# Transformer layer with attention, retention and product-key expert lookup

A Trainium2 kernel in raw Bass, and a series of changes to it. Each change is traced through the code, then its result is given.

The kernel normalises 256 token rows and 16 meta rows, projects them through `w_in`, runs attention and retention heads, applies `w_out`, normalises again, and adds a product-key expert layer before a final normalisation. The sync engine streams weights through four `w_raw` buffers. The scalar engine rounds each weight into `w_hi`, the gpsimd or vector engine forms the remainder `w_lo`, and the tensor engine accumulates the products in PSUM. The gains and biases of the first two normalisations share the buffer `gb`, while those of the last one go to `gb_last`. Explicit semaphores order the engines: `ln_part` counts normalised column groups, `hot_used` counts one-hot fills consumed, and `gb_in` counts gain and bias DMAs.

## The inputs

The reference program's inputs, by name, type and shape:

~~~text
x: float32 [1, 256, 2048]
meta_tokens: float32 [16, 2048]
ln_in_g: float32 [2048]
ln_in_b: float32 [2048]
w_in: float32 [1, 2048, 5376]
att_sinks: float32 [1, 16]
w_out: float32 [1, 2048, 2048]
ln_mix_g: float32 [1, 2048]
ln_mix_b: float32 [1, 2048]
peer_wq: float32 [1, 2048, 2048]
peer_subkeys: float32 [1, 8, 2, 128, 128]
peer_u: float32 [1, 16384, 2048]
peer_v: float32 [1, 16384, 2048]
ln_ffn_g: float32 [1, 2048]
ln_ffn_b: float32 [1, 2048]
~~~

## The kernel

This version passes the check below. Parts that the changes do not touch are left out, as marked.

~~~python
import math
from contextlib import ExitStack
import concourse.bass as bass
from concourse import mybir
F32 = mybir.dt.float32
F32R = mybir.dt.float32r
U32 = mybir.dt.uint32
ALU = mybir.AluOpType
ACT = mybir.ActivationFunctionType
AX = mybir.AxisListType
P = 128
D = 2048
KC = D // P
META = 16
TILES = 2
TOK = TILES * P
KEYS = META + TOK
GCOLS = 512
QK = 2
LOADS = KC // QK
LATE = 3 * LOADS // 4
NRAW, NSPLIT = 4, 6
STAGES = 3
AQ_HEADS, AHD = 16, 64
RET_HEADS, RHD = 4, 256
COL_AK = AQ_HEADS * AHD
COL_RET = COL_AK + 4 * AHD
LN_EPS = 1e-5
ALPHA = 2.0 ** 0.25
NEG = -1e30
NORM_TILES = (TILES, 1, TILES, TILES)
PH, TOPK, NKEY = 8, 16, 128
PICKS = PH * TOPK
PARTS = PH
SLOTS = (8, 4)
OCT = 8
TURNS = TOPK // OCT
GROUP = 4
PAIR = GROUP // 2
BANKS = 4
GRID_BANKS = 2
ROUNDS = P // (BANKS * GROUP)
FILLS = BANKS * 2
POOL_FILLS = (3, 7)
HOT_SLOTS = 3
V_RAW, V_SPLIT = 4, 2
C_ROPE_A = 0
C_ROPE_R = C_ROPE_A + 3 * 64
C_MASK = C_ROPE_R + 3 * 256
C_DECAY = C_MASK + 144 + 256
C_END = C_DECAY + RET_HEADS * 2 * TOK
def projection_groups():
    groups = [("aq", 0, 512, (0, 1)), ("aq", 512, 512, (0, 1)), ("akv", COL_AK, 256, (0, 1, 2))]
    width = RET_HEADS * RHD
    for pair in range(2):
        for n, kind in enumerate(("rq", "rk", "rv", "rg")):
            groups.append((kind, COL_RET + n * width + pair * 512, 512,
                           (0, 1) if kind in ("rq", "rg") else (0, 1, 2)))
    return groups
GROUPS = projection_groups()
# ... lines 61 to 85 left out
SCHED = schedule()
# ... lines 87 to 99 left out
        def tile(key, engines):
            self.unit[key] = len(self.readers)
            self.readers.append(tuple(engines))
# ... lines 103 to 140 left out
PLAN = Plan()
def build(nc, x, meta, ln_in_g, ln_in_b, w_in, sinks, w_out, ln_mix_g, ln_mix_b, wq, subkeys,
          peer_u, peer_v, ln_ffn_g, ln_ffn_b, consts, ident_c, iota_c, out):
    with ExitStack() as ctx:
        sem = lambda name: ctx.enter_context(nc.semaphore(name))
        def at(name, shape, offset, dt=F32):
            return nc.alloc_sbuf_tensor_at(name, [P] + shape, dt, offset=offset)
        small = lambda name, shape, dt=F32: ctx.enter_context(nc.sbuf_tensor(name, [P] + shape, dt))
# ... lines 149 to 161 left out
        KB = 1024
# ... lines 163 to 205 left out
        U = [at(f"U{i}", [D], r) for i, r in enumerate((r_tail, r_tail + 8 * KB, r_hT, r_hT + 8 * KB)
# ... lines 207 to 213 left out
        dots = at("dots", [TILES * PICKS], r_hT + 16 * KB)
        v_raw = [at(f"v_raw{i}", [D], r) for i, r in enumerate((r_work, r_qT, r_tail, r_tail + 8 * KB))]
        v_hi = [at(f"v_hi{i}", [D], r, F32R) for i, r in enumerate((r_hT, r_stream))]
        v_lo = [at(f"v_lo{i}", [D], r + 8 * KB, F32R) for i, r in enumerate((r_hT, r_stream))]
        g_hi = at("g_hi", [V_SPLIT, TOK], r_tail + 16 * KB, F32R)
        g_lo = at("g_lo", [V_SPLIT, TOK], r_tail + 18 * KB, F32R)
        gb_last = at("gb_last", [2, D], r_rest)
        result = at("result", [TILES, D], r_rest + 16 * KB)
        h_saved = nc.dram_tensor("h_saved", (TOK, D), F32, kind="Internal").ap()
        def psum(name, dt=F32):
            return ctx.enter_context(nc.psum_tensor(name, [P, 512], dt))
        pj = [psum(f"pj{i}") for i in range(4)]
        tb = [psum(f"tb{i}") for i in range(2)]
        db = [psum(f"db{i}") for i in range(2)]
        consts_in = sem("consts_in")
        x_in = [sem(f"x_in{i}") for i in range(3)]
        gb_in = sem("gb_in")
        raw_in = [sem(f"raw_in{i}") for i in range(NRAW)]
        hi_done = sem("hi_done")
        lo_done = {"pool": sem("lo_done_pool"), "dve": sem("lo_done_dve")}
        w_used = sem("w_used")
        saved, back = sem("saved"), sem("back")
        tables_in = sem("tables_in")
        pj_full = sem("pj_full")
        pj_read = {"dve": sem("pj_read_dve"), "act": sem("pj_read_act")}
        t_full, t_hi = sem("t_full"), sem("t_hi")
        t_read = {"dve": sem("t_read_dve"), "act": sem("t_read_act")}
        d_full, d_read = sem("d_full"), sem("d_read")
        stage_full = sem("stage_full")
        dve_step = sem("dve_step")
        act_step = sem("act_step")
        norm_var, norm_sd = sem("norm_var"), sem("norm_sd")
        ln_part, ln_done = sem("ln_part"), sem("ln_done")
        soft_max, soft_exp, soft_prob = sem("soft_max"), sem("soft_exp"), sem("soft_prob")
        ret_gated = sem("ret_gated")
        gate_ready, keys_taken = sem("gate_ready"), sem("keys_taken")
        gvar, gsd = sem("gvar"), sem("gsd")
        picks_ready = sem("picks_ready")
        fexp_in, fexp_out = sem("fexp_in"), sem("fexp_out")
        def rope_tab(kind, b, n):
            half = AHD // 2 if kind[0] == "a" else RHD // 2
            o = (C_ROPE_A if kind[0] == "a" else C_ROPE_R) + b * 2 * half
            return consts_sb[0:n, o:o + half], consts_sb[0:n, o + half:o + 2 * half]
        mask = [consts_sb[:, C_MASK:C_MASK + 144], consts_sb[:, C_MASK + 144:C_MASK + 400]]
        decay = consts_sb[:, C_DECAY:C_END].rearrange("p (h m q) -> p h m q", h=RET_HEADS, m=2)
        rows = lambda b: META if b == 2 else P
        spots = {0: (0, P), 1: (P, TOK), 2: (TOK, KEYS)}
        keyspots = {2: (0, META), 0: (META, META + P), 1: (META + P, KEYS)}
        lo = [0, META]
        nkeys = [META + P, TOK]
        loads = [(w_in, c0, n, q) for _, c0, n, _ in GROUPS for q in range(LOADS)]
        loads += [(src, g * GCOLS, GCOLS, q) for src in (w_out, wq) for g in range(4) for q in range(LOADS)]
        first_out = len(GROUPS) * LOADS
        first_wq = first_out + 4 * LOADS
        last_unit = [PLAN.unit[("proj", g, GROUPS[g][3][-1])] for g in range(len(GROUPS))]
        last_unit += [PLAN.unit[(kind, g, b)] for kind, b in (("out", 1), ("pq", 3)) for g in range(4)]
        def wait_used(eng, n):
            group, q = divmod(n, LOADS)
            if q == LOADS - 1:
                eng.wait_ge(pj_full, last_unit[group] + 1)
            else:
                eng.wait_ge(w_used, group * (LOADS - 1) + q + 1)
        def lo_by(n):
            return "dve" if n >= first_out + 2 * LOADS - 2 else "pool"
        def wait_split(eng, n):
            eng.wait_ge(lo_done[lo_by(n)], sum(lo_by(m) == lo_by(n) for m in range(n + 1)))
        def split_rest(eng, n):
            cols = loads[n][2]
            eng.tensor_tensor(w_lo[:, n % NSPLIT, :, 0:cols], w_raw[:, n % NRAW, :, 0:cols],
                              w_hi[:, n % NSPLIT, :, 0:cols].bitcast(F32), ALU.subtract).then_inc(lo_done[lo_by(n)], 1)
        def wait_t_read(eng, t):
            last, count = PLAN.t_read[t]
            eng.wait_ge(t_read[last], count)
# ... lines 287 to 298 left out
        v_added = sem("v_added")
        v_rounded, v_split, v_used = sem("v_rounded"), sem("v_split"), sem("v_used")
        out_done = sem("out_done")
        acc = [tb + db, pj]
        by_key = lambda n: qT[:, n, :].rearrange("p (m k) -> p m k", m=16)
        sv, si, sif = by_key(0), by_key(1).bitcast(U32), by_key(2)
        fv = qT[:, 3, 0:PICKS].rearrange("p (m k) -> p m k", m=8)
        fi = qT[:, 3, PICKS:].bitcast(U32).rearrange("p (m k) -> p m k", m=8)
        by_half = lambda n: qT[:, n, :].rearrange("p (s m k) -> p s m k", s=2, m=8)
        fab, fabf = by_half(4).bitcast(U32), by_half(5)
        block = ctx.enter_context(nc.Block())
        @block.sync
        def _(sp):
            sp.dma_start(h[:, 0, :], x[0:P, :]).then_inc(x_in[0], 16)
            sp.dma_start(h[:, 1, :], x[P:TOK, :]).then_inc(x_in[1], 16)
            sp.dma_start(gb[:, 0, :], ln_in_g.partition_broadcast(P)).then_inc(gb_in, 16)
            sp.dma_start(gb[:, 1, :], ln_in_b.partition_broadcast(P)).then_inc(gb_in, 16)
            sp.dma_start(ident[:, :], ident_c).then_inc(consts_in, 16)
            sp.dma_start(xm, meta).then_inc(x_in[2], 16)
            sp.dma_start(iota[:, :], iota_c).then_inc(consts_in, 16)
            sp.dma_start(sink[:, :], sinks.partition_broadcast(P)).then_inc(consts_in, 16)
            for n, (src, c0, cols, q) in enumerate(loads):
                if n >= NRAW:
                    wait_split(sp, n - NRAW)
                sp.dma_start(w_raw[:, n % NRAW, :, 0:cols],
                             src[q * QK * P:(q + 1) * QK * P, c0:c0 + cols]
                             .rearrange("(k p) c -> p k c", p=P)).then_inc(raw_in[n % NRAW], 16)
                if n == NRAW + NSPLIT - 1:
                    sp.wait_ge(ln_part, 4 * TILES)
                    sp.wait_ge(ln_done, 1)
                    sp.dma_start(consts_sb[:, :], consts).then_inc(tables_in, 16)
                    for tile in range(TILES):
                        sp.dma_start(h_saved[tile * P:(tile + 1) * P, :], h[:, tile, :]).then_inc(saved, 16)
                if n == first_out + LATE + NSPLIT - 1:
# ... lines 333 to 335 left out
                    for tile in range(TILES):
                        sp.dma_start(h[:, tile, :], h_saved[tile * P:(tile + 1) * P, :]).then_inc(back, 16)
                    sp.dma_start(gb[:, 0, :], ln_mix_g.partition_broadcast(P)).then_inc(gb_in, 16)
                    sp.dma_start(gb[:, 1, :], ln_mix_b.partition_broadcast(P)).then_inc(gb_in, 16)
                if n > first_wq and (n % LOADS == 0 or n == len(loads) - 1):
                    sub = (n - first_wq) // LOADS - (n % LOADS == 0)
# ... lines 342 to 346 left out
            def load_chunk(c, k):
                sp.dma_start(v_raw[k][:, :], peer_v[bass.ts(c, P), :]).then_inc(v_in[k], 16)
            for k in range(V_RAW):
# ... lines 350 to 353 left out
                if k == 3:
                    sp.wait_ge(hot_used, 2 + TILES * ROUNDS * FILLS)
                load_chunk(k, k)
            for first, end in ((1, 16), (16, NKEY // V_RAW)):
# ... lines 358 to 361 left out
                if first == 1:
                    sp.wait_ge(v_split, 16)
                    sp.dma_start(gb_last[:, 0, :], ln_ffn_g.partition_broadcast(P)).then_inc(gb_in, 16)
                    sp.dma_start(gb_last[:, 1, :], ln_ffn_b.partition_broadcast(P)).then_inc(gb_in, 16)
            for tile in range(TILES):
                for half in range(2):
                    cols = slice(half * D // 2, (half + 1) * D // 2)
                    sp.wait_ge(ln_part, 4 * (2 * TILES + tile) + 2 * half + 2)
                    sp.dma_start(out[tile * P:(tile + 1) * P, cols], result[:, tile, cols]).then_inc(out_done, 16)
            sp.wait_ge(out_done, 32 * TILES)
        @block.tensor
        def _(pe):
            def unit_bank(u):
                if u >= 4:
                    for e, n in PLAN.freed[u - 4].items():
                        pe.wait_ge(pj_read[e], n)
                return pj[u % 4]
            def t_bank(t):
                if t >= 2:
                    wait_t_read(pe, t - 2)
                return tb[t % 2]
            def d_bank(d):
                if d >= 2:
                    pe.wait_ge(d_read, d - 1)
                return db[d % 2]
            def product(units, group, q0, q1, lhs, rows_of, cols, ready=None):
                for q in range(q0, q1):
                    n = group * LOADS + q
# ... lines 390 to 406 left out
            for job in SCHED:
# ... lines 408 to 448 left out
                elif kind == "attS":
                    _, g, tile = job
                    if (g, tile) == (0, 0):
                        wait_t_read(pe, PLAN.t[("rope", 2, 2)][0])
                    for i, d in enumerate(PLAN.d[job]):
                        bank = d_bank(d)
# ... lines 455 to 467 left out
                    def pv(pair):
                        wait_t_read(pe, PLAN.t[job][pair])
                        for e in range(2):
                            o = out_bank[64 * e:64 * e + 64, pair * P:(pair + 1) * P]
                            nc.tensor.matmul(o, av[0:n0, 2 if tile == 0 else 0, 64 * g:64 * g + 64],
                                             pT[0:n0, pair % 2, 2 * e, :], start=True, stop=False)
                            last = nc.tensor.matmul(o, av[:, tile, 64 * g:64 * g + 64],
                                                    pT[:, pair % 2, 2 * e + 1, :], start=False, stop=True)
                        return last
# ... lines 477 to 492 left out
                elif kind == "retS":
                    hd = job[1]
                    c = 2 * (hd % 2)
                    d0, d1 = PLAN.d[job]
                    wait_t_read(pe, PLAN.t[("rope", 4 if hd < 2 else 8, 2)][0])
                    bank = d_bank(d0)
                    for k in range(2):
# ... lines 500 to 578 left out
            for e in ("act", "dve"):
                pe.wait_ge(t_read[e], max(n for last, n in PLAN.t_read if last == e))
            pe.wait_ge(d_read, sum(map(len, PLAN.d.values())))
            pe.wait_ge(pj_read["act"], PLAN.freed[-1]["act"])
            def seed(tile, c):
                return nc.tensor.matmul(acc[tile][c][:, :], alphaI[:, :], h[:, tile, c * 512:(c + 1) * 512],
                                        start=True, stop=False, skip_group_check=True)
            for tile in range(TILES):
# ... lines 587 to 600 left out
                with pe.Fori(0, ROUNDS) as i:
                    r = i + tile * ROUNDS
                    for b in range(BANKS):
                        pe.wait_ge(grid_read, r * BANKS + b + 1)
                        bank = pj[b % GRID_BANKS]
                        for f in range(2):
                            g = 2 * b + f
                            if tile == 0:
                                pe.wait_ge(hot_full[0], i * FILLS + g + 1)
                                src = hot[0][f]
                            elif g in POOL_FILLS:
                                m = POOL_FILLS.index(g)
                                pe.wait_ge(hot_full[0], i * len(POOL_FILLS) + (ROUNDS * FILLS + m + 1))
                                src = hot[0][m]
                            else:
                                m = sum(x not in POOL_FILLS for x in range(g))
                                pe.wait_ge(hot_full[1], i * (FILLS - len(POOL_FILLS)) + m + 1)
                                src = hot[1][m % HOT_SLOTS]
                            for j in range(PAIR):
# ... lines 620 to 627 left out
            def chunk(c, k):
                pe.wait_ge(v_split, c + 1)
                for tile in range(TILES):
                    cols = slice(tile * P, (tile + 1) * P)
                    for n in range(4):
                        d = slice(n * 512, (n + 1) * 512)
                        for g, v in ((g_hi, v_hi), (g_hi, v_lo), (g_lo, v_hi)):
                            last = nc.tensor.matmul(acc[tile][n][:, :], g[:, k, cols], v[k][:, d],
                                                    start=False, stop=False, skip_group_check=True)
                    last.then_inc(v_added if tile == 0 else v_used, 1)
# ... lines 638 to 641 left out
        def _(act):
            steps = [0]
            def link(ins):
                steps[0] += 1
                ins.then_inc(act_step, 1)
                act.wait_ge(act_step, steps[0])
            def norm_sqrt(n):
                act.wait_ge(norm_var, n + 1)
                sd = rstd[:, 0, 0:NORM_TILES[n]]
                nc.scalar.activation(sd, sd, ACT.Sqrt).then_inc(norm_sd, 1)
            def gate_exp(tile):
                act.wait_ge(fexp_in, (tile + 1) * PARTS)
                nc.scalar.activation(gates[:, tile, :], gates[:, tile, :], ACT.Exp).then_inc(fexp_out, 1)
            rounded = [0]
            def round_weights(until):
                for n in range(rounded[0], min(until, len(loads))):
                    act.wait_ge(raw_in[n % NRAW], 16 * (n // NRAW + 1))
                    if n >= NSPLIT:
                        wait_used(act, n - NSPLIT)
                    cols = loads[n][2]
                    nc.scalar.copy(w_hi[:, n % NSPLIT, :, 0:cols], w_raw[:, n % NRAW, :, 0:cols]).then_inc(hi_done, 1)
                    rounded[0] = n + 1
            for job in SCHED:
# ... lines 665 to 689 left out
                elif kind == "rope":
# ... lines 691 to 702 left out
                    dst = {"aq": lambda: qT[:, 4 * g:4 * g + 4, b * P:(b + 1) * P],
                           "akv": lambda: kT[:, :, k0:k1],
                           "rq": lambda: rqT[:, :, b * P:(b + 1) * P],
                           "rk": lambda: rkT[:, :, k0:k1]}[gk]()
                    nc.scalar.copy(dst, src).then_inc(t_read["act"], 1)
                elif kind == "copy":
                    _, g, b = job
# ... lines 710 to 716 left out
                    if GROUPS[g][0] == "akv":
                        act.wait_ge(pj_read["dve"], PLAN.freed[u]["dve"])
                        nc.scalar.copy(av[0:n, b, :], pj[u % 4][0:n, P:2 * P]).then_inc(pj_read["act"], 1)
                    elif GROUPS[g][0] == "rv":
                        nc.scalar.copy(rv[0:n, b, :], pj[u % 4][0:n, :]).then_inc(pj_read["act"], 1)
                    else:
                        nc.scalar.activation(rg[:, b, :], pj[u % 4][:, :], ACT.Silu).then_inc(pj_read["act"], 1)
                elif kind == "attS":
                    _, g, tile = job
# ... lines 726 to 731 left out
                elif kind == "attO":
                    _, g, tile = job
                    n0 = META if tile == 0 else P
                    for pair, t in enumerate(PLAN.t[job]):
# ... lines 736 to 738 left out
                        if tile == 0:
                            nc.scalar.copy(dst[0:META, :, 0, :], src[0:META, :, 0, :])
                            nc.scalar.copy(dst[:, :, 1, :], src[:, :, 1, :]).then_inc(t_read["act"], 1)
                        else:
                            nc.scalar.copy(dst, src).then_inc(t_read["act"], 1)
                elif kind == "retO":
                    act.wait_ge(gvar, job[1] + 1)
# ... lines 746 to 758 left out
                elif kind == "pq":
                    for b in range(4):
                        u = PLAN.unit[("pq", job[1], b)]
                        act.wait_ge(pj_full, u + 1)
                        nc.scalar.copy(pqT[:, 4 * job[1] + b, :], pj[u % 4][:, 0:TOK]).then_inc(pj_read["act"], 1)
                elif kind == "ps":
                    _, tile, b = job
                    if (tile, b) == (1, 0):
                        act.wait_ge(keys_taken, PARTS)
                    u = PLAN.unit[job]
                    act.wait_ge(pj_full, u + 1)
                    nc.scalar.copy(work[:, b * 512:(b + 1) * 512], pj[u % 4][:, :]).then_inc(pj_read["act"], 1)
            def turn_over(tile):
                act.wait_ge(u_free, SLOTS[0] + (tile + 1) * PICKS)
                d = dots[:, tile * PICKS:(tile + 1) * PICKS]
                nc.scalar.activation(d, d, ACT.Gelu).then_inc(gelus, 1)
                act.wait_ge(weights_t, tile + 1)
                nc.scalar.copy(turned[:, :, :], acc[0][1][:, 0:3 * P].rearrange("p (s t) -> p s t", s=3)
                               ).then_inc(turned_ready, 1)
            def copy_grids(r, tile, first):
                for b in range(BANKS):
                    act.wait_ge(hot_used, 2 + r * FILLS + 2 * b + 2)
                    nc.scalar.copy(grid[:, :, bass.ds(first + b * GROUP, GROUP)].rearrange("p a t -> p t a"),
                                   pj[b % GRID_BANKS][:, :].rearrange("p (t a) -> p t a", t=GROUP)).then_inc(grid_read, 1)
            gate_exp(0)
            turn_over(0)
            for r in range(ROUNDS):
                if r == ROUNDS - 2:
                    gate_exp(1)
                copy_grids(r, 0, r * BANKS * GROUP)
            def round_rows(k, loaded, used=None):
                act.wait_ge(v_in[k], loaded * 16)
                if used is not None:
                    act.wait_ge(v_used, used)
                nc.scalar.copy(v_hi[k % V_SPLIT][:, :], v_raw[k][:, :]).then_inc(v_rounded, 1)
            def round_grid(c, k):
                nc.scalar.copy(g_hi[:, k % V_SPLIT, :], grid[:, bass.ds(c, 1), :].rearrange("p a t -> p (a t)")
                               ).then_inc(g_rounded, 1)
# ... lines 797 to 813 left out
        def link(ins):
            dve_steps[0] += 1
            ins.then_inc(dve_step, 1)
            nc.vector.wait_ge(dve_step, dve_steps[0])
        def take_lot(eng, lot_, taken, r, i):
            eng.tensor_copy(lot_[:, :, :], turned[:, :, bass.ts(i, BANKS * GROUP)]).then_inc(taken, 1)
            eng.wait_ge(taken, r + 1)
        def fill_hot(eng, lot_, rows_, f, tokens, done):
            for j in tokens:
                one = lambda s: lot_[:, s, f * PAIR + j:f * PAIR + j + 1]
                eng.tensor_scalar(rows_[:, 0, j, :], iota[:, :], one(0), None, ALU.is_equal)
                last = eng.tensor_scalar(rows_[:, 1, j, :], iota[:, :], one(1), one(2), ALU.is_equal, ALU.mult)
            if tokens[-1] == PAIR - 1:
                last.then_inc(done, 1)
        def norm_rows(number, n=P):
            tiles = slice(0, NORM_TILES[number])
            for tile in range(NORM_TILES[number]):
                last = nc.vector.bn_aggr(mv[0:n, tile, :], stats[0:n, tile, :, :].rearrange("p a b -> p (a b)"))
            link(last)
            if n < P:
                link(nc.vector.memset(rstd[:, 0, tiles], 1.0))
            nc.vector.tensor_scalar_add(rstd[0:n, 0, tiles], mv[0:n, tiles, 1], LN_EPS).then_inc(norm_var, 1)
            nc.vector.wait_ge(norm_sd, number + 1)
            link(nc.vector.reciprocal(rstd[0:n, 1, tiles], rstd[0:n, 0, tiles]))
        def norm_columns(parts, gain_bias, done):
            for dst, src, n, tile, cols in parts:
                last = nc.vector.scalar_tensor_tensor(out=dst, in0=src, scalar=mv[0:n, tile, 0:1],
                                                      in1=gain_bias[0:n, 0, cols], op0=ALU.subtract, op1=ALU.mult)
            link(last)
            for dst, src, n, tile, cols in parts:
                nc.vector.scalar_tensor_tensor(out=dst, in0=dst, scalar=rstd[0:n, 1, tile:tile + 1],
                                               in1=gain_bias[0:n, 1, cols], op0=ALU.mult, op1=ALU.add).then_inc(done, 1)
        @block.vector
        def _(dve):
            def best_keys(tile, part):
# ... lines 849 to 852 left out
                def step(f):
                    for s, m in enumerate(ms):
                        last = f(s, m)
                    link(last)
# ... lines 857 to 861 left out
                both = slice(2 * part, 2 * part + 2)
                nc.vector.tensor_copy(sif[:, both, :], si[:, both, :]).then_inc(keys_taken, 1)
            def picks(tile, part):
                dve.wait_ge(keys_taken, tile * PARTS + part + 1)
                m, m0 = part, 2 * part
                a, b = sv[:, m0, :], sv[:, m0 + 1, :]
# ... lines 868 to 884 left out
                link(nc.vector.tensor_tensor(e, fabf[:, :, m, :].unsqueeze(3).to_broadcast(every),
                                             iota[:, 0:TOPK].unsqueeze(1).unsqueeze(1).to_broadcast(every), ALU.is_equal))
                link(nc.vector.tensor_tensor(e, e, sif[:, m0:m0 + 2, :].unsqueeze(2).to_broadcast(every), ALU.mult))
                sub = halves[:, tile, :, m * TOPK:(m + 1) * TOPK]
                link(nc.vector.reduce_sum(sub, e, AX.X))
                nc.vector.scalar_tensor_tensor(out=by_pick(ids[:, tile, :])[:, m, :], in0=sub[:, 0, :],
                                               scalar=float(NKEY), in1=sub[:, 1, :],
                                               op0=ALU.mult, op1=ALU.add).then_inc(picks_ready, 1)
            by_pick = lambda t: t.rearrange("p (m k) -> p m k", m=PH)
            def norm_gates(tile):
                dve.wait_ge(fexp_out, tile + 1)
                gv = by_pick(gates[:, tile, :])
                link(nc.vector.reduce_sum(gsum[:, 0, :], gv, AX.X))
                link(nc.vector.reciprocal(gsum[:, 1, :], gsum[:, 0, :]))
                link(nc.vector.tensor_tensor(gv, gv, gsum[:, 1, :].unsqueeze(2).to_broadcast([P, PH, TOPK]), ALU.mult))
            def rope(src, dst, heads, half, cos, sin, n, twice):
                r = lambda a: a[0:n, 0:heads * 2 * half].rearrange("p (a s c) -> p a s c", a=heads, s=2)
                bc = lambda tab: tab.unsqueeze(1).unsqueeze(1).to_broadcast([n, heads, 2, half])
                a, b = r(ropeA), r(ropeB)
                s4 = src.rearrange("p (a s c) -> p a s c", a=heads, s=2)
                nc.vector.tensor_tensor(a, s4, bc(cos), ALU.mult)
                ins = nc.vector.tensor_tensor(b, s4, bc(sin), ALU.mult)
                ins.then_inc(pj_read["dve"], 1)
                return a, b
            def ln_rest(t, part, src):
                dve.wait_ge(t_hi, PLAN.t_split[t] + 1)
                nc.vector.tensor_tensor(hT_lo[part], src, hT[part].bitcast(F32), ALU.subtract).then_inc(t_read["dve"], 1)
            split = [0]
            def split_weights(until):
                for n in range(split[0], min(until, len(loads))):
                    if lo_by(n) == "dve":
                        dve.wait_ge(hi_done, n + 1)
                        split_rest(nc.vector, n)
                    split[0] = n + 1
            for job in SCHED:
                kind = job[0]
                if kind == "out":
                    split_weights((len(GROUPS) + job[1]) * LOADS + job[3] + NSPLIT)
                elif kind == "pq":
                    split_weights((len(GROUPS) + 4 + job[1] + 1) * LOADS + NSPLIT)
                if kind == "ln" and job[1] == "meta":
                    t = PLAN.t[job][0]
                    part = (slice(None), slice(None), slice(TOK, KEYS))
                    ln_rest(t, part, tb[t % 2][:, 0:KC * META].rearrange("p (k n) -> p k n", k=KC))
                elif kind == "ln":
                    if job[1] == "in":
                        for tile in range(TILES):
                            dve.wait_ge(x_in[tile], 16)
                            for c in range(4):
                                last = nc.vector.bn_stats(stats[:, tile, c, :], h[:, tile, c * 512:(c + 1) * 512])
                        link(last)
                        norm_rows(0)
                        dve.wait_ge(gb_in, 32)
                    else:
                        norm_rows(2)
                        dve.wait_ge(gb_in, 64)
                    def rests(q):
                        for tile in range(TILES):
                            t = PLAN.t[job][TILES * q + tile]
                            part = (slice(None), slice(4 * q, 4 * q + 4), slice(*spots[tile]))
                            ln_rest(t, part, tb[t % 2][:, :].rearrange("p (k n) -> p k n", k=4))
                    for q in range(4):
                        cols = slice(512 * q, 512 * q + 512)
                        norm_columns([(h[:, tile, cols], h[:, tile, cols], P, tile, cols) for tile in range(TILES)],
                                     gb, ln_part)
                        if q:
                            rests(q - 1)
                    rests(3)
                    if job[1] == "in":
                        dve.wait_ge(x_in[2], 16)
                        for c in range(4):
                            last = nc.vector.bn_stats(stats[0:META, 0, c, :], xm[:, c * 512:(c + 1) * 512])
                        link(last)
                        norm_rows(1, META)
                        norm_columns([(xm, xm, META, 0, slice(None))], gb, ln_done)
                elif kind == "retT":
                    t = PLAN.t[job][0]
                    part = (slice(None), slice(8 + 2 * job[1], 10 + 2 * job[1]), slice(None))
                    dve.wait_ge(t_hi, PLAN.t_split[t] + 1)
                    nc.vector.tensor_tensor(mixT_lo[part].rearrange("p c (t n) -> p t c n", t=2),
                                            tb[t % 2][:, :].rearrange("p (t c n) -> p t c n", t=2, c=2),
                                            mixT[part].bitcast(F32).rearrange("p c (t n) -> p t c n", t=2),
                                            ALU.subtract).then_inc(t_read["dve"], 1)
                elif kind == "turn":
                    _, g, b = job
                    gk = GROUPS[g][0]
                    u = PLAN.unit[("proj", g, b)]
                    n = rows(b)
                    half = AHD // 2 if gk[0] == "a" else RHD // 2
                    heads = {"aq": 8, "akv": 2, "rq": 2, "rk": 2}[gk]
                    cos, sin = rope_tab(gk, b, n)
                    if g == 0 and b == 0:
                        dve.wait_ge(tables_in, 16)
                    dve.wait_ge(pj_full, u + 1)
                    a, bb = rope(pj[u % 4][0:n, 0:heads * 2 * half], None, heads, half, cos, sin, n, gk == "akv")
                    dve.wait_ge(pj_read["dve"], PLAN.freed[u]["dve"])
                    s = PLAN.stage[job]
                    if s >= STAGES:
                        dve.wait_ge(t_full, PLAN.stage_t[s - STAGES] + 1)
                    st = stage[0:n, s % STAGES, :]
                    if gk == "akv":
                        o = st[:, 0:2 * P].rearrange("p (a t s c) -> p a t s c", a=2, t=2, s=2)
                        for copy in range(2):
                            nc.vector.tensor_tensor(o[:, :, copy, 0, :], a[:, :, 0, :], bb[:, :, 1, :], ALU.subtract)
                            last = nc.vector.tensor_tensor(o[:, :, copy, 1, :], a[:, :, 1, :], bb[:, :, 0, :], ALU.add)
                    else:
                        o = st.rearrange("p (a s c) -> p a s c", a=heads, s=2)
                        nc.vector.tensor_tensor(o[:, :, 0, :], a[:, :, 0, :], bb[:, :, 1, :], ALU.subtract)
                        last = nc.vector.tensor_tensor(o[:, :, 1, :], a[:, :, 1, :], bb[:, :, 0, :], ALU.add)
                    last.then_inc(stage_full, 1)
                    dve.wait_ge(stage_full, s + 1)
                elif kind == "attS":
# ... lines 997 to 1001 left out
                    if n:
                        before = ("attO", (n - 1) // 2, (n - 1) % 2)
                        dve.wait_ge(t_full, PLAN.t[before][3] + 1)
                    for i, d in enumerate(PLAN.d[job]):
                        dve.wait_ge(d_full, d + 1)
# ... lines 1007 to 1087 left out
            for j in range(TILES * PARTS):
                tile = j // PARTS
                after = divmod(j + 2, PARTS) if j + 2 < TILES * PARTS else None
                for turn in range(TURNS):
                    for n in range((j * TURNS + turn) * OCT, (j * TURNS + turn + 1) * OCT):
                        slot = n % SLOTS[tile]
                        row = U[slot][:, :]
                        before = tile * (PICKS // SLOTS[0])
                        dve.wait_ge(u_in[slot], (before + (n - tile * PICKS) // SLOTS[tile] + 1) * 16)
                        nc.vector.tensor_tensor_reduce(out=row, in0=row, in1=h[:, tile, :], scale=1.0,
                                                       scalar=0.0, op0=ALU.mult, op1=ALU.add,
                                                       accum_out=dots[:, n:n + 1]).then_inc(u_free, 1)
                    if turn == 0 and after:
                        best_keys(*after)
                if j % PARTS == PARTS - 2:
                    norm_gates(tile)
                if j % PARTS == PARTS - 1:
                    dve.wait_ge(gelus, tile + 1)
                    d = dots[:, tile * PICKS:(tile + 1) * PICKS]
                    nc.vector.tensor_tensor(d, d, gates[:, tile, :], ALU.mult).then_inc(weights, 1)
                if after:
                    picks(*after)
            dve.wait_ge(turned_ready, 2)
            mine = [f for f in range(FILLS) if f not in POOL_FILLS]
            with dve.Fori(0, ROUNDS) as i:
                take_lot(nc.vector, lot[1], lot_taken[1], i, i)
                for m, f in enumerate(mine):
                    before = mine[m - HOT_SLOTS] if m >= HOT_SLOTS else mine[m - HOT_SLOTS + len(mine)] - FILLS
                    dve.wait_ge(hot_used, i * FILLS + (2 + ROUNDS * FILLS + before + 1))
                    fill_hot(nc.vector, lot[1], hot[1][m % HOT_SLOTS], f, range(PAIR), hot_full[1])
                dve.wait_ge(hot_full[1], (i + 1) * len(mine))
            def split_chunk(c, k):
                dve.wait_ge(v_rounded, c + 1)
                nc.vector.tensor_tensor(v_lo[k % V_SPLIT][:, :], v_raw[k][:, :], v_hi[k % V_SPLIT][:, :].bitcast(F32),
                                        ALU.subtract)
                dve.wait_ge(g_rounded, c + 1)
                nc.vector.tensor_tensor(g_lo[:, k % V_SPLIT, :], grid[:, bass.ds(c, 1), :].rearrange("p a t -> p (a t)"),
                                        g_hi[:, k % V_SPLIT, :].bitcast(F32), ALU.subtract).then_inc(v_split, 1)
            with dve.Fori(0, NKEY // V_RAW) as i:
                for k in range(V_RAW):
                    split_chunk(i * V_RAW + k, k)
            for tile in range(TILES):
                dve.wait_ge((v_added, v_used)[tile], NKEY)
                for c in range(4):
                    last = nc.vector.bn_stats(stats[:, tile, c, :], acc[tile][c][:, :])
            link(last)
            norm_rows(3)
            dve.wait_ge(gb_in, 96)
            for tile in range(TILES):
                for half in range(2):
                    groups = [(c, slice(512 * c, 512 * c + 512)) for c in (2 * half, 2 * half + 1)]
                    norm_columns([(result[:, tile, cols], acc[tile][c][:, :], P, tile, cols) for c, cols in groups],
                                 gb_last, ln_part)
        @block.gpsimd
        def _(pool):
            for n in range(len(loads)):
                if lo_by(n) == "pool":
                    pool.wait_ge(hi_done, n + 1)
                    split_rest(nc.gpsimd, n)
            nc.gpsimd.engine_nop().then_inc(u_free, SLOTS[0])
            nc.gpsimd.engine_nop().then_inc(hot_used, 2)
            nc.gpsimd.engine_nop().then_inc(grid_read, GRID_BANKS)
            ids_flat = ids[:, :, :].rearrange("p t n -> p (t n)")
            def gather(n, turn, k, slots):
                pool.wait_ge(u_free, n * OCT + (k + 1 + SLOTS[0] - slots))
                nc.gpsimd.sem_inc(slot_seen, 1)
                nc.gpsimd.indirect_dma_start(
                    out=U[k % slots][:, :], out_offset=None, in_=peer_u,
                    in_offset=bass.IndirectOffsetOnAxis(ap=idq[:, turn, k:k + 1], axis=0)
                ).then_inc(u_in[k % slots], 16)
            for tile in range(TILES):
                with pool.Fori(0, PARTS) as i:
                    part = i + tile * PARTS
                    pool.wait_ge(picks_ready, part + 1)
                    for turn in range(TURNS):
                        n = part * TURNS + turn
                        nc.gpsimd.tensor_copy(idq[:, turn, :], ids_flat[:, bass.ts(n, OCT)]).then_inc(ids_staged, 1)
                        pool.wait_ge(ids_staged, n + 1)
                        for k in range(OCT):
                            if tile == 0 and turn == 0 and k == 2:
                                pool.wait_ge(pj_full, PLAN.unit[("pq", 3, 3)] + 1)
                            gather(n, turn, k, SLOTS[tile])
                            if tile == 1:
                                if turn == 0 and k == 0:
                                    pool.wait_ge(turned_ready, 1)
                                    take_lot(nc.gpsimd, lot[0], lot_taken[0], i, i)
                                f = turn * (OCT // PAIR) + k // PAIR
                                if k % PAIR == 0:
                                    pool.wait_ge(hot_used, i * FILLS + f + 1)
                                    nc.gpsimd.sem_inc(slot_seen, 1)
                                fill_hot(nc.gpsimd, lot[0], hot[0][f % 2], f, (k % PAIR,), hot_full[0])
                    if tile == 1:
                        pool.wait_ge(hot_full[0], (i + 1) * FILLS)
                        nc.gpsimd.sem_inc(slot_seen, 1)
            pool.wait_ge(turned_ready, 2)
            with pool.Fori(0, ROUNDS) as i:
                take_lot(nc.gpsimd, lot[0], lot_taken[0], i + ROUNDS, i)
                for m, f in enumerate(POOL_FILLS):
                    pool.wait_ge(hot_used, i * FILLS + (2 + ROUNDS * FILLS - FILLS + f + 1))
                    nc.gpsimd.sem_inc(slot_seen, 1)
                    fill_hot(nc.gpsimd, lot[0], hot[0][m], f, range(PAIR), hot_full[0])
                pool.wait_ge(hot_full[0], i * len(POOL_FILLS) + (ROUNDS * FILLS + len(POOL_FILLS)))
                nc.gpsimd.sem_inc(slot_seen, 1)
def constants():
# ... lines 1192 to 1214 left out
    return c, np.eye(P, dtype=f), np.tile(np.arange(P, dtype=f), (P, 1))
def kernel(x, meta_tokens, ln_in_g, ln_in_b, w_in, att_sinks, w_out, ln_mix_g, ln_mix_b,
# ... lines 1217 to 1233 left out
    for name, value in given.items():
        arrays["in_" + name] = a = np.ascontiguousarray(value)
        args.append(nc.dram_tensor("in_" + name, a.shape, mybir.dt.from_np(a.dtype), kind="ExternalInput").ap())
    out = nc.dram_tensor("layer_out", (TOK, D), F32, kind="ExternalOutput").ap()
# ... lines 1238 to 1241 left out
~~~

## The check

Each version is built for the chip and then run in the instruction-level simulator with its race detector on. The run must end, and the outputs must be finite and agree with the reference within bounds. A version can fail by a data race (a PSUM bank conflict among them), a semaphore race, a deadlock, NaN or inf, wrong values, a read of memory that it has not written, or a refusal by the build. The simulator fills memory that was never written with NaN and refuses most reads of bytes that still belong to an earlier tile.

## Change 1, to the kernel above

~~~diff
--- before.py
+++ after.py
@@ -228,6 +228,7 @@
         consts_in = sem("consts_in")
         x_in = [sem(f"x_in{i}") for i in range(3)]
         gb_in = sem("gb_in")
+        gb_half_in = [sem(f"gb_half_in{i}") for i in range(2)]
         raw_in = [sem(f"raw_in{i}") for i in range(NRAW)]
         hi_done = sem("hi_done")
         lo_done = {"pool": sem("lo_done_pool"), "dve": sem("lo_done_dve")}
@@ -246,7 +247,7 @@
         ln_part, ln_done = sem("ln_part"), sem("ln_done")
         soft_max, soft_exp, soft_prob = sem("soft_max"), sem("soft_exp"), sem("soft_prob")
         ret_gated = sem("ret_gated")
-        gate_ready, keys_taken = sem("gate_ready"), sem("keys_taken")
+        keys_taken = sem("keys_taken")
         gvar, gsd = sem("gvar"), sem("gsd")
         picks_ready = sem("picks_ready")
         fexp_in, fexp_out = sem("fexp_in"), sem("fexp_out")
@@ -311,8 +312,9 @@
         def _(sp):
             sp.dma_start(h[:, 0, :], x[0:P, :]).then_inc(x_in[0], 16)
             sp.dma_start(h[:, 1, :], x[P:TOK, :]).then_inc(x_in[1], 16)
-            sp.dma_start(gb[:, 0, :], ln_in_g.partition_broadcast(P)).then_inc(gb_in, 16)
-            sp.dma_start(gb[:, 1, :], ln_in_b.partition_broadcast(P)).then_inc(gb_in, 16)
+            for half, cols in enumerate((slice(0, D // 2), slice(D // 2, D))):
+                sp.dma_start(gb[:, 0, cols], ln_in_g[cols].partition_broadcast(P)).then_inc(gb_half_in[half], 16)
+                sp.dma_start(gb[:, 1, cols], ln_in_b[cols].partition_broadcast(P)).then_inc(gb_half_in[half], 16)
             sp.dma_start(ident[:, :], ident_c).then_inc(consts_in, 16)
             sp.dma_start(xm, meta).then_inc(x_in[2], 16)
             sp.dma_start(iota[:, :], iota_c).then_inc(consts_in, 16)
@@ -897,7 +899,7 @@
                 link(nc.vector.reduce_sum(gsum[:, 0, :], gv, AX.X))
                 link(nc.vector.reciprocal(gsum[:, 1, :], gsum[:, 0, :]))
                 link(nc.vector.tensor_tensor(gv, gv, gsum[:, 1, :].unsqueeze(2).to_broadcast([P, PH, TOPK]), ALU.mult))
-            def rope(src, dst, heads, half, cos, sin, n, twice):
+            def rope(src, heads, half, cos, sin, n):
                 r = lambda a: a[0:n, 0:heads * 2 * half].rearrange("p (a s c) -> p a s c", a=heads, s=2)
                 bc = lambda tab: tab.unsqueeze(1).unsqueeze(1).to_broadcast([n, heads, 2, half])
                 a, b = r(ropeA), r(ropeB)
@@ -934,10 +936,9 @@
                                 last = nc.vector.bn_stats(stats[:, tile, c, :], h[:, tile, c * 512:(c + 1) * 512])
                         link(last)
                         norm_rows(0)
-                        dve.wait_ge(gb_in, 32)
                     else:
                         norm_rows(2)
-                        dve.wait_ge(gb_in, 64)
+                        dve.wait_ge(gb_in, 32)
                     def rests(q):
                         for tile in range(TILES):
                             t = PLAN.t[job][TILES * q + tile]
@@ -945,6 +946,8 @@
                             ln_rest(t, part, tb[t % 2][:, :].rearrange("p (k n) -> p k n", k=4))
                     for q in range(4):
                         cols = slice(512 * q, 512 * q + 512)
+                        if job[1] == "in" and q % 2 == 0:
+                            dve.wait_ge(gb_half_in[q // 2], 32)
                         norm_columns([(h[:, tile, cols], h[:, tile, cols], P, tile, cols) for tile in range(TILES)],
                                      gb, ln_part)
                         if q:
@@ -976,7 +979,7 @@
                     if g == 0 and b == 0:
                         dve.wait_ge(tables_in, 16)
                     dve.wait_ge(pj_full, u + 1)
-                    a, bb = rope(pj[u % 4][0:n, 0:heads * 2 * half], None, heads, half, cos, sin, n, gk == "akv")
+                    a, bb = rope(pj[u % 4][0:n, 0:heads * 2 * half], heads, half, cos, sin, n)
                     dve.wait_ge(pj_read["dve"], PLAN.freed[u]["dve"])
                     s = PLAN.stage[job]
                     if s >= STAGES:
@@ -1132,7 +1135,7 @@
                     last = nc.vector.bn_stats(stats[:, tile, c, :], acc[tile][c][:, :])
             link(last)
             norm_rows(3)
-            dve.wait_ge(gb_in, 96)
+            dve.wait_ge(gb_in, 64)
             for tile in range(TILES):
                 for half in range(2):
                     groups = [(c, slice(512 * c, 512 * c + 512)) for c in (2 * half, 2 * half + 1)]
~~~

The change loads `ln_in_g` and `ln_in_b` into `gb` by column halves counted on `gb_half_in`, lowers the later `gb_in` waits to 32 and 64, and drops `gate_ready` and unused `rope` parameters. Two things are to be checked: whether the lowered `gb_in` values match the DMAs still counted there, and whether each `gb_half_in` wait covers all columns of `gb` that `norm_columns` then reads.

The four opening DMAs now count on `gb_half_in`, two per half. That leaves `gb_in` with four increments of 16: the `ln_mix_g` and `ln_mix_b` loads into `gb`, then the `ln_ffn_g` and `ln_ffn_b` loads into `gb_last`. The last two stand behind `sp.wait_ge(v_split, 16)`, and `split_chunk` counts `v_split` on the vector engine after the mix normalisation. At `dve.wait_ge(gb_in, 32)` only the two mix loads can have counted, so 32 means both are complete. The final 64 is the sum of all four.

For the columns, `q` 0 and 1 read 0 to 1023 behind `gb_half_in[0]` at 32, and `q` 2 and 3 read 1024 to 2047 behind `gb_half_in[1]` at 32. Each value is the full total of its semaphore, so both rows of that half have landed. The meta call with `slice(None)` follows the loop, behind both waits. The mix loads overwrite `gb` only after sync has seen `ln_part` at 8 and `ln_done` at 1, so these reads are over by then.

Verdict: it passes the check.

Result: the version passed the check.

## Change 2, on top of change 1

~~~diff
--- before.py
+++ after.py
@@ -1135,7 +1135,7 @@
                     last = nc.vector.bn_stats(stats[:, tile, c, :], acc[tile][c][:, :])
             link(last)
             norm_rows(3)
-            dve.wait_ge(gb_in, 64)
+            dve.wait_ge(gb_in, 96)
             for tile in range(TILES):
                 for half in range(2):
                     groups = [(c, slice(512 * c, 512 * c + 512)) for c in (2 * half, 2 * half + 1)]
~~~

The change raises the `gb_in` value that the vector engine awaits before the final normalisation from 64 to 96. Two things are to be checked: whether both rows of `gb_last` have landed before `norm_columns` reads them, and whether the DMAs that increment `gb_in` over the whole kernel bring it to the awaited value.

Both rows of `gb_last` are written by the `ln_ffn_g` and `ln_ffn_b` DMAs, each adding 16 to `gb_in`. The `ln_mix_g` and `ln_mix_b` loads add 16 each before them. When all four have landed, `gb_in` stands at 64, and both rows of `gb_last` are then complete. A wait for a larger value cannot let `norm_columns` read them too early.

The opening loads of `gb` no longer count here: their four DMAs increment `gb_half_in[0]` and `gb_half_in[1]`. The total of `gb_in` over the kernel is therefore 4 × 16 = 64, and `dve.wait_ge(gb_in, 96)` lacks 32 with no DMA left to supply it.

The vector engine stops after `norm_rows(3)`. The input and mix normalisations gave `ln_part` 8 each, so it stays at 16. Sync's first output store waits for `4 * (2 * TILES + tile) + 2 * half + 2`, which is 18 for tile 0 and half 0. Its increments 17 and 18 come from the `norm_columns` calls behind the stopped wait, so sync stops too and `out` is never written.

Verdict: it deadlocks.

Result: the version deadlocked.

~~~text
DeadlockException: Deadlock detected!
simulate(): machine quiescent with 17 timeline(s) still parked — deadlock:
  core 0 I-569: parked on SemWait { wait: SyncWait { sync_type: semaphore, id: 132, ant_name: Some("ln_part"), wait_mode: sem_ge_imm, wait_value: Some(18), wait_reg: None }, receive_overhead_ns: 0 }
  core 0 I-6964: parked on SemWait { wait: SyncWait { sync_type: semaphore, id: 104, ant_name: Some("gb_in"), wait_mode: sem_ge_imm, wait_value: Some(96), wait_reg: None }, receive_overhead_ns: 7 }
  core 0 I-6965: parked on DeviceAcquire { device: Engine { engine: DVE, component: WAIT_STAGE }, role: OTHER, parts: DeviceParts { mask: 65535, mode: 0 } }
  core 0 I-6967: parked on DeviceAcquire { device: Engine { engine: DVE, component: WAIT_STAGE }, role: OTHER, parts: DeviceParts { mask: 65535, mode: 0 } }
[cut]
~~~

## Change 3, on top of change 1

~~~diff
--- before.py
+++ after.py
@@ -228,7 +228,6 @@
         consts_in = sem("consts_in")
         x_in = [sem(f"x_in{i}") for i in range(3)]
         gb_in = sem("gb_in")
-        gb_half_in = [sem(f"gb_half_in{i}") for i in range(2)]
         raw_in = [sem(f"raw_in{i}") for i in range(NRAW)]
         hi_done = sem("hi_done")
         lo_done = {"pool": sem("lo_done_pool"), "dve": sem("lo_done_dve")}
@@ -312,9 +311,9 @@
         def _(sp):
             sp.dma_start(h[:, 0, :], x[0:P, :]).then_inc(x_in[0], 16)
             sp.dma_start(h[:, 1, :], x[P:TOK, :]).then_inc(x_in[1], 16)
-            for half, cols in enumerate((slice(0, D // 2), slice(D // 2, D))):
-                sp.dma_start(gb[:, 0, cols], ln_in_g[cols].partition_broadcast(P)).then_inc(gb_half_in[half], 16)
-                sp.dma_start(gb[:, 1, cols], ln_in_b[cols].partition_broadcast(P)).then_inc(gb_half_in[half], 16)
+            for cols in (slice(0, D // 2), slice(D // 2, D)):
+                sp.dma_start(gb[:, 0, cols], ln_in_g[cols].partition_broadcast(P)).then_inc(gb_in, 16)
+                sp.dma_start(gb[:, 1, cols], ln_in_b[cols].partition_broadcast(P)).then_inc(gb_in, 16)
             sp.dma_start(ident[:, :], ident_c).then_inc(consts_in, 16)
             sp.dma_start(xm, meta).then_inc(x_in[2], 16)
             sp.dma_start(iota[:, :], iota_c).then_inc(consts_in, 16)
@@ -938,7 +937,7 @@
                         norm_rows(0)
                     else:
                         norm_rows(2)
-                        dve.wait_ge(gb_in, 32)
+                        dve.wait_ge(gb_in, 96)
                     def rests(q):
                         for tile in range(TILES):
                             t = PLAN.t[job][TILES * q + tile]
@@ -947,7 +946,7 @@
                     for q in range(4):
                         cols = slice(512 * q, 512 * q + 512)
                         if job[1] == "in" and q % 2 == 0:
-                            dve.wait_ge(gb_half_in[q // 2], 32)
+                            dve.wait_ge(gb_in, 32 + 16 * q)
                         norm_columns([(h[:, tile, cols], h[:, tile, cols], P, tile, cols) for tile in range(TILES)],
                                      gb, ln_part)
                         if q:
@@ -1115,7 +1114,8 @@
             with dve.Fori(0, ROUNDS) as i:
                 take_lot(nc.vector, lot[1], lot_taken[1], i, i)
                 for m, f in enumerate(mine):
-                    before = mine[m - HOT_SLOTS] if m >= HOT_SLOTS else mine[m - HOT_SLOTS + len(mine)] - FILLS
+                    last = max(x for x in range(len(mine)) if x % HOT_SLOTS == m % HOT_SLOTS)
+                    before = mine[m - HOT_SLOTS] if m >= HOT_SLOTS else mine[last] - FILLS
                     dve.wait_ge(hot_used, i * FILLS + (2 + ROUNDS * FILLS + before + 1))
                     fill_hot(nc.vector, lot[1], hot[1][m % HOT_SLOTS], f, range(PAIR), hot_full[1])
                 dve.wait_ge(hot_full[1], (i + 1) * len(mine))
@@ -1135,7 +1135,7 @@
                     last = nc.vector.bn_stats(stats[:, tile, c, :], acc[tile][c][:, :])
             link(last)
             norm_rows(3)
-            dve.wait_ge(gb_in, 64)
+            dve.wait_ge(gb_in, 128)
             for tile in range(TILES):
                 for half in range(2):
                     groups = [(c, slice(512 * c, 512 * c + 512)) for c in (2 * half, 2 * half + 1)]
~~~

The change counts the four half-column loads of `gb` on `gb_in` instead of `gb_half_in`, renumbers the waits on it, and rewrites how `before` is found for `hot[1]`. Two things are to be checked: whether `gb_in` at 32 means that both first-half loads of `gb` have landed, and whether the `hot_used` wait ensures that a `hot[1]` slot has been read before `fill_hot` rewrites it.

Sync issues four half-column loads of `gb` in a row, each adding 16 to `gb_in`, with no wait between them. The first two fill columns 0 to 1023 of both rows, the last two columns 1024 to 2047. At `q` 0 the vector engine waits for `32 + 16 * q`, which is 32, half of the 64 in flight.

The Trainium skill, page "DMA: Bandwidth & Descriptors", states that a DMA's increments arrive separately from the engines carrying it, and that DMAs sharing a semaphore can fill each other's count. So 8 increments from each of the four loads already make 32, while both first-half loads are unfinished. `norm_columns` may then read `gb[:, 0, cols]` before its gain has landed. This is a fault on a chip too. At `q` 2 the value 64 is the total issued so far and is safe.

In the fill loop, `mine` is [0, 1, 2, 4, 5, 6], and `last` is 3, 4, 5 for `m` 0, 1, 2. `before` is −4, −3, −2, naming each slot's last fill of the previous trip, so that wait holds. The wait at 32 remains a semaphore race.

Verdict: it fails with a semaphore race.

Result: the version failed with a semaphore race.

~~~text
SemaphoreRace: DVE (I-5000) waits for semaphore $104 gb_in >= 32, which can be met by SP (I-112) (incremented it to 16), SP (I-113) (incremented it to 32) and also by SP (I-114) (incremented it to 48), SP (I-115) (incremented it to 64): on hardware the wait may pass after either.
~~~
